# A change to a kernel

A Trainium2 kernel in raw Bass. Each change is traced through the code before it is run; then its result is given, and at the end why.

## The inputs

From the reference program:

~~~python
D_MODEL = 1024
BATCH = 1
SEQ = 1024
DEPTH = 2
CHUNK = 64
Q_BLOCK = 128
F32 = jnp.float32
HEAD_DIM = 64
N_HEADS_SB = 8
N_HEADS_FOX = 8
FORGET_BIAS = 3.0
N_HEADS_DSA = 16
DSA_LATENT = 192
DSA_ROPE = 64
DSA_KEY_DIM = DSA_ROPE + DSA_LATENT
DSA_V_HEAD = 64
IDX_HEADS = 16
IDX_DIM = 64
IDX_TOPK = 256
IDX_SCALE = (IDX_HEADS * IDX_DIM) ** -0.5
ROPE_THETA = 500000.0
D_FF = 2816
CONV_WIDTH = 3
LN_EPS = 1e-5
ALPHA = (2 * DEPTH) ** 0.25
BETA = (8 * DEPTH) ** -0.25
W_IN_AB = 3 * (N_HEADS_SB + N_HEADS_FOX) * HEAD_DIM + N_HEADS_FOX
W_IN_C = N_HEADS_DSA * DSA_KEY_DIM + DSA_ROPE + DSA_LATENT + IDX_HEADS * IDX_DIM + IDX_DIM + IDX_HEADS
kernel_name = 'hybrid_stickbreak_fox_dsa_convffn'
_drawn_inputs = setup_inputs
def setup_inputs(seed: int = 0) -> dict:
    key = jax.random.key(seed)
    ks = jax.random.split(key, 32)
    nrm = lambda k, shape, scale: jax.random.normal(k, shape, F32) * scale
    offsets = jax.random.randint(ks[1], (BATCH, 1), 0, 4096, dtype=jnp.int32)
    positions = (offsets + jnp.arange(SEQ, dtype=jnp.int32)[None, :]).astype(jnp.int32)
    inp = {'x': nrm(ks[0], (BATCH, SEQ, D_MODEL), 1.0), 'positions': positions}
    d_in = D_MODEL ** -0.5
    inp['l0_w_in'] = nrm(ks[2], (D_MODEL, W_IN_AB), d_in)
    inp['l0_b_f'] = FORGET_BIAS + nrm(ks[3], (N_HEADS_FOX,), 0.1)
    inp['l0_w_o'] = nrm(ks[4], (D_MODEL, D_MODEL), d_in * BETA)
    inp['l0_ln1_g'] = 1.0 + nrm(ks[5], (D_MODEL,), 0.02)
    inp['l0_ln1_b'] = nrm(ks[6], (D_MODEL,), 0.02)
    inp['l0_w_up'] = nrm(ks[7], (D_MODEL, 2 * D_FF), d_in)
    inp['l0_conv_w'] = nrm(ks[8], (CONV_WIDTH, D_FF), CONV_WIDTH ** -0.5)
    inp['l0_conv_b'] = nrm(ks[9], (D_FF,), 0.02)
    inp['l0_w_down'] = nrm(ks[10], (D_FF, D_MODEL), D_FF ** -0.5 * BETA)
    inp['l0_ln2_g'] = 1.0 + nrm(ks[11], (D_MODEL,), 0.02)
    inp['l0_ln2_b'] = nrm(ks[12], (D_MODEL,), 0.02)
    inp['l1_w_in'] = nrm(ks[13], (D_MODEL, W_IN_C), d_in)
    inp['l1_w_uv'] = nrm(ks[14], (N_HEADS_DSA, DSA_LATENT, DSA_V_HEAD), DSA_LATENT ** -0.5)
    inp['l1_w_o'] = nrm(ks[15], (N_HEADS_DSA * DSA_V_HEAD, D_MODEL), (N_HEADS_DSA * DSA_V_HEAD) ** -0.5 * BETA)
    inp['l1_ln1_g'] = 1.0 + nrm(ks[16], (D_MODEL,), 0.02)
    inp['l1_ln1_b'] = nrm(ks[17], (D_MODEL,), 0.02)
    inp['l1_w_up'] = nrm(ks[18], (D_MODEL, 2 * D_FF), d_in)
    inp['l1_conv_w'] = nrm(ks[19], (CONV_WIDTH, D_FF), CONV_WIDTH ** -0.5)
    inp['l1_conv_b'] = nrm(ks[20], (D_FF,), 0.02)
    inp['l1_w_down'] = nrm(ks[21], (D_FF, D_MODEL), D_FF ** -0.5 * BETA)
    inp['l1_ln2_g'] = 1.0 + nrm(ks[22], (D_MODEL,), 0.02)
    inp['l1_ln2_b'] = nrm(ks[23], (D_MODEL,), 0.02)
    return inp
def setup_inputs(seed=0):
    import zlib
    import numpy as np
    out = dict(_drawn_inputs(seed))
    spreads = {}
    factors = {'l0_b_f': 64.0,
     'l0_conv_b': 8.0,
     'l0_ln2_g': 2.688,
     'l1_ln1_g': 2.785,
     'l1_ln1_b': 2.782,
     'l1_conv_b': 8.0,
     'l1_ln2_g': 7.971,
     'l1_ln2_b': 8.211}
    for name, (base, spread) in spreads.items():
        noise = np.random.default_rng([zlib.crc32(name.encode()), seed]).standard_normal(out[name].shape)
        drawn = base * np.exp(spread * noise) if base else spread * noise
        out[name] = __import__('jax').numpy.asarray(drawn.astype(out[name].dtype))
    for name, factor in factors.items():
        out[name] = (out[name] * factor).astype(out[name].dtype)
    return out
~~~

## The kernel

This version passes the check below. Parts that the changes do not touch are left out, as marked.

~~~python
import numpy as np
from contextlib import ExitStack
import concourse.bass as bass
from concourse import mybir
F32 = mybir.dt.float32
BF16 = mybir.dt.bfloat16
I32 = mybir.dt.int32
ALU = mybir.AluOpType
ACT = mybir.ActivationFunctionType
AX = mybir.AxisListType
P = 128
D_MODEL = 1024
SEQ = 1024
DEPTH = 2
KT = D_MODEL // P
TB = SEQ // P
HALF = SEQ // 2
CHUNK = 64
HEAD_DIM = 64
N_SB = 8
N_FOX = 8
N_PAIRS = (N_SB + N_FOX) // 2
# ... lines 23 to 29 left out
IDX_SCALE = float(IDX_HEADS * IDX_DIM) ** -0.5
SB_SCALE = float(HEAD_DIM) ** -0.5
# ... lines 32 to 37 left out
MASKED = -1e30
HIDDEN_SCORE = -1e38
TAKEN_SCORE = -3e38
SLOTS = 4
# ... lines 42 to 54 left out
def trailing(pair, slot, kind, prev, lag, after_turn=None):
# ... lines 56 to 62 left out
def wait_if(eng, semaphore, value):
    if not isinstance(value, int) or value > 0:
        eng.wait_ge(semaphore, value)
# ... lines 66 to 73 left out
        self.base, self.used_base = dict(uses), dict(used)
        self.order, self.per_iter = [], {s: 0 for s in range(SLOTS)}
        for slot, _ in pieces:
# ... lines 77 to 90 left out
def program(nc, t_in, out):
    with ExitStack() as ctx:
# ... lines 93 to 99 left out
        class Room:
            def __init__(self, at):
                self.at = at
            def __call__(self, name, shape, dt):
                t = sb(name, shape, dt, self.at)
                self.at += (int(np.prod(shape[1:])) * (2 if dt == BF16 else 4) + 31) // 32 * 32
                return t
# ... lines 107 to 115 left out
        ident = keep("ident", [P, P], F32)
        ident_b = keep("ident_b", [P, P], BF16)
        mask_strict = keep("mask_strict", [P, P], BF16)
        mask_causal = keep("mask_causal", [P, P], BF16)
# ... lines 120 to 126 left out
        tiny = keep("tiny", [P, 8], F32)
        ones = keep("ones", [P, 1], F32)
# ... lines 129 to 133 left out
        xt_hi = wroom("xt_hi", [P, KT, SEQ], BF16)
        xt_lo = wroom("xt_lo", [P, KT, SEQ], BF16)
# ... lines 136 to 138 left out
        ps = ctx.enter_context(nc.psum_tensor("ps", [P, 8, 512], F32))
        def banks(b):
            return ps[:, b:b + 2, :].rearrange("p a n -> p (a n)")
# ... lines 142 to 148 left out
        feed_qkv = Feed(uses, used, lambda n, i: t_in["l0_qkv"][3 * i + n], [(0, 1024), (1, 1024), (2, 1024)],
                        N_PAIRS, counted=False)
# ... lines 151 to 159 left out
        feed_o0 = strips("l0_o", 4, 2)
# ... lines 161 to 175 left out
        def load_first(sp, feed):
            for n in range(len(feed.pieces)):
                if feed.order[n] == 0:
                    load_piece(sp, feed, n, 0)
        def load_rest(sp, feed):
            for n in range(len(feed.pieces)):
                if feed.order[n] > 0:
                    load_piece(sp, feed, n, 0)
            if feed.iters > 1:
                with sp.Fori(1, feed.iters) as i:
                    for n in range(len(feed.pieces)):
                        load_piece(sp, feed, n, i)
        def split_piece(pool, feed, n, i):
            slot, cols = feed.pieces[n]
            pool.wait_ge(w_loaded[slot], 16 * (feed.use(n, i) + 1))
            pool.wait_ge(w_used[slot], feed.used(n, i))
            pool.tensor_tensor(w_hi[slot][:, 0:cols], w_stage[slot][:, 0:cols], ones[:, 0:1].to_broadcast([P, cols]),
                               ALU.mult).then_inc(w_cast[slot], 1)
            pool.wait_ge(w_cast[slot], feed.use(n, i) + 1)
            pool.tensor_tensor(w_lo[slot][:, 0:cols], w_stage[slot][:, 0:cols], w_hi[slot][:, 0:cols],
                               ALU.subtract).then_inc(w_split[slot], 1)
        def split_first(pool, feed, ns=range(SLOTS)):
            for n in range(len(feed.pieces)):
                if feed.order[n] == 0 and feed.slot(n) in ns:
                    split_piece(pool, feed, n, 0)
        def split_rest(pool, feed):
            for n in range(len(feed.pieces)):
                if feed.order[n] > 0:
                    split_piece(pool, feed, n, 0)
            if feed.iters > 1:
                with pool.Fori(1, feed.iters) as i:
                    for n in range(len(feed.pieces)):
                        split_piece(pool, feed, n, i)
        def products(pe, feed, n, i, bank, act_hi, act_lo, k0, k1, first, last):
            slot = feed.slot(n)
            pe.wait_ge(w_split[slot], feed.use(n, i) + 1)
            for k in range(k0, k1):
                wh = w_hi[slot][:, (k - k0) * P:(k - k0 + 1) * P]
                wl = w_lo[slot][:, (k - k0) * P:(k - k0 + 1) * P]
                for m, (w, a) in enumerate(((wh, act_hi), (wh, act_lo), (wl, act_hi))):
                    for h in range(2):
                        mm = pe.matmul(ps[:, bank + h, :], w, a[:, k, h * HALF:(h + 1) * HALF],
                                       start=(first and k == k0 and m == 0),
                                       stop=(last and k == k1 - 1 and m == 2))
            mm.then_inc(w_used[slot], 1)
        def product_part(pe, feed, n, h, ks):
            slot, bank = feed.slot(n), 2 * n
            for k in ks:
                wh, wl = w_hi[slot][:, k * P:(k + 1) * P], w_lo[slot][:, k * P:(k + 1) * P]
                for m, (w, a) in enumerate(((wh, xt_hi), (wh, xt_lo), (wl, xt_hi))):
# ... lines 226 to 239 stand in the diff
        wf_lo = room("wf_lo", [P, KT, 8], BF16)
        gate_b = room("gate_b", [8, 1], F32)
        low = Room(res_at)
        cum_rows = low("cum_rows", [96, SEQ], BF16)
        cum_pick = low("cum_pick", [96, N_FOX, P], BF16)
        gate_x = low("gate_x", [8, SEQ], F32)
        gate_a = low("gate_a", [8, SEQ], F32)
        gate_m = low("gate_m", [8, SEQ], F32)
        gate_c = low("gate_c", [8, SEQ], F32)
        gate_p = low("gate_p", [8, SEQ], BF16)
        tables = nc.dram_tensor("rope_tables", (4, P, SEQ), F32, kind="Internal").ap()
        s_pos, s_wf = sem("pos_loaded"), sem("wf_loaded")
        s_xt = [sem(f"xt_loaded{k}") for k in range(KT)]
        s_xh, s_xl = sem("xt_hi_written"), sem("xt_lo_written")
        s_const = sem("const_step")
# ... lines 255 to 260 stand in the diff
        pi_b = float(np.floor(rest * 2 ** 17) / 2 ** 17)
# ... lines 262 to 392 stand in the diff
        score_z = [low(f"score_z{b}", [P, SEQ], F32) for b in range(2)]
        soft_a = [low(f"soft_a{b}", [P, SEQ], F32) for b in range(2)]
        prob = [low(f"prob{b}", [P, SEQ], F32) for b in range(2)]
        assert low.at <= arena
        room = Room(arena)
        mix_hi = room("mix_hi", [P, KT, SEQ], BF16)
        mix_lo = room("mix_lo", [P, KT, SEQ], BF16)
        prob += [room(f"prob{b}", [P, SEQ], F32) for b in range(2, 4)]
        z_at += [room.at, room.at + 4 * KB]
        score_z += [room(f"score_z{b}", [P, SEQ], F32) for b in range(2, 4)]
# ... lines 403 to 408 stand in the diff
        s_sfree = sem("score_bank_read")
        s_r, s_ab, s_e, s_ln, s_sc, s_sub = [sem(n) for n in
            ("relu_ready", "abs_ready", "exp_ready", "log1p_ready", "suffix_ready", "exponent_ready")]
        s_mx, s_nm, s_ri = sem("max_ready"), sem("neg_max_ready"), sem("inverse_ready")
        s_ph = sem("prob_hi_written")
        s_wsb, s_wfox = sem("sb_weights_ready"), sem("fox_weights_ready")
        s_pv, s_oh, s_ol = sem("pv_ready"), sem("mix_hi_written"), sem("mix_lo_written")
# ... lines 416 to 439 stand in the diff
                    mm.then_inc(s_pj, 1)
        def proj_slot(pe, slot, pair):
            for e, slots in enumerate(half_slots):
                if slot in slots:
                    at, of = slots.index(slot), len(slots)
                    proj_half(pe, e, pair, range((8 * at + of - 1) // of, (8 * at + 8 + of - 1) // of))
        def proj_ends(slot, pair, project, first):
# ... lines 447 to 462 stand in the diff
            if e == 4:
# ... lines 464 to 470 stand in the diff
            wait_if(dve, s_qk, STEPS * (pair - 1) + 8 * (hh + 1))
            dve.wait_ge(s_pjl, 6 * pair + 4)
            rows = slice(hh * HEAD_DIM, (hh + 1) * HEAD_DIM)
            for dst, src in ((q_hi, nq_hi), (q_lo, nq_lo), (k_hi, nk_hi), (k_lo, nk_lo)):
                dve.tensor_copy(dst[rows, :], src[rows, :]).then_inc(s_cur, 1)
        def make_current_v(dve, hh, pair):
            wait_if(dve, s_pv, 4 * (pair - 1) + 2 * (hh + 1))
            dve.wait_ge(s_pjl, 6 * pair + 6)
            cols = slice(hh * HEAD_DIM, (hh + 1) * HEAD_DIM)
            for dst, src in ((v_hi, nv_hi), (v_lo, nv_lo)):
                dve.tensor_copy(dst[:, :, cols], src[:, :, cols]).then_inc(s_curv, 1)
        def batch_list(t):
            i, at = query_block(t), batches_through(t) - (2 if query_block(t) >= 4 else 1)
            if i < 4:
                return [(at, 0, i + 1)]
            return [(at, 0, 4), (at + 1, 4, i - 3)]
        def group_end(t):
            return t % 8 // 4 if t % 4 == 3 else None
        class Turning:
            def __init__(self, tag, prob, parts, pt_hi, pt_lo, group_done):
# ... lines 491 to 493 left out
                self.hi = sem(f"{tag}_turned_hi")
                self.lo = sem(f"{tag}_turned_lo")
                assert BATCHES % 2 == 0
            def turn(self, pe, pair, t, weights, ready, in_parts):
                pe.wait_ge(weights, ready)
                for n, j0, m in batch_list(t):
                    wait_if(pe, self.lo, BATCHES * pair + n - 1)
# ... lines 501 to 527 left out
        parts0 = [[sb(f"prob_{n}{b}", [P, SEQ], BF16, z_at[b] + 2 * KB * a) for a, n in enumerate(("hi", "lo"))]
                  for b in range(4)]
# ... lines 530 to 537 left out
        def pair_tensor(pe, pair, kind, prev, project):
            for slot in slots_of(kind, prev, 5):
                if kind:
# ... lines 541 to 548 left out
                    for c in range(0, n, 512):
# ... lines 550 to 555 left out
                        for m, (a, b) in enumerate(parts):
                            mm = pe.matmul(bank[:, 0:w], a, b, start=(m == 0), stop=(m == 2 and kind == "sb" and not ends))
                        if kind == "fox":
                            mm = pe.matmul(bank[:, 0:w], pick_now[:, hh, :], cum_rows[:, c:c + w],
                                           start=False, stop=not ends)
                        if ends:
                            mask = mask_strict if kind == "sb" else mask_causal
                            mm = pe.matmul(bank[:, w - P:w], ident_b[:, :], mask[:, :], start=False, stop=True)
                    mm.then_inc(s_qk, 1)
                    if project:
                        proj_slot(pe, slot, pair + 1)
                for part, cuts in enumerate((((0, 3), (0, 1)), ((3, TB), (1, TB // 2)))):
# ... lines 568 to 571 left out
                    hh, g = group // 2, group % 2
                    if g == 0 and part == 0:
                        pe.wait_ge(s_curv, 4 * p + 2 * (hh + 1))
                    if part == 0:
                        pe.wait_ge(turning.lo, BATCHES * p + batches_through(4 * group + 3))
                        wait_if(pe, s_ol, 4 * p + group)
                    for j in range(*cuts[g]):
                        qs = max(0, j - 4) * P if g == 0 else j * P
                        ends = j == (TB, TB // 2)[g] - 1
                        for m, (v, pt) in enumerate(((v_hi, pt_hi), (v_lo, pt_hi), (v_hi, pt_lo))):
                            mm = pe.matmul(ps[hh * 64:hh * 64 + 64, 7, qs:512], v[:, j, hh * 64:hh * 64 + 64],
                                           pt[g][:, j, qs:512], start=(j == 0 and m == 0),
                                           stop=(ends and m == 2), skip_group_check=True)
# ... lines 585 to 590 stand in the diff
                    turning.turn(pe, p, t, s_wfox, STEPS * (p - N_SB // 2) + t + 1, True)
        def mix_views(group, pair):
            hh, g = group // 2, group % 2
            rows, cols = slice(hh * 64, hh * 64 + 64), slice((1 - g) * 512, (1 - g) * 512 + 512)
            return mix_hi[rows, pair, cols], mix_lo[rows, pair, cols], ps[rows, 7, :]
        def pair_scalar(act, pair, kind, prev, project):
            own = pair - N_SB // 2
            for slot in slots_of(kind, prev, 5):
                t, n = slot, (query_block(slot) + 1) * P
                for e, p in proj_ends(slot, pair, project, prev is None) if kind else ():
# ... lines 601 to 606 stand in the diff
                    p, group = found
                    hi, _, src = mix_views(group, p)
                    act.wait_ge(s_pv, 4 * p + group + 1)
                    act.activation(hi, src, ACT.Copy).then_inc(s_oh, 1)
                if kind == "sb":
                    act.wait_ge(s_qk, STEPS * pair + t + 1)
                    wait_if(act, s_sub, STEPS * pair + t - 3)
                    act.activation(score_z[t % 4][:, 0:n], banks(2 * (t % 2))[:, 0:n], ACT.Copy,
                                   scale=SB_SCALE).then_inc(s_sfree, 1)
                two_back, p2, t2 = trailing(pair, slot, kind, prev, 2)
                n2 = (query_block(t2) + 1) * P
                if two_back == "fox":
                    act.wait_ge(s_ri, STEPS * (p2 - N_SB // 2) + t2 + 1)
                    wait_if(act, turning.made, turning.prob_free(p2, t2))
                    act.activation(parts0[t2 % 4][0][:, 0:n2], prob[t2 % 4][:, 0:n2], ACT.Copy,
                                   scale=row_inv[:, t2 % 4:t2 % 4 + 1]).then_inc(s_ph, 1)
                if kind == "fox":
                    act.wait_ge(s_nm, STEPS * (pair - N_SB // 2) + t + 1)
# ... lines 625 to 629 left out
                    act.activation(prob[t % 4][:, 0:n], banks(2 * (t % 2))[:, 0:n], ACT.Exp, scale=SB_SCALE,
                                   bias=neg_max[:, t % 4:t % 4 + 1],
# ... lines 632 to 634 left out
                if one_back == "sb":
                    act.wait_ge(s_ab, STEPS * p1 + t1 + 1)
                    act.activation(soft, soft, ACT.Exp, scale=-1.0).then_inc(s_e, 1)
                if two_back == "sb":
                    w = prob[t2 % 4][:, 0:n2]
                    act.wait_ge(s_sub, STEPS * p2 + t2 + 1)
                    act.activation(w, w, ACT.Exp).then_inc(s_wsb, 1)
# ... lines 642 to 701 left out
        def split_qkv_hi(pool, n, pair):
            pool.wait_ge(w_loaded[n], 16 * (feed_qkv.use(n, pair) + 1))
            pool.wait_ge(s_pj, 6 * (pair - 1) + 2 * (n + 1))
            pool.tensor_tensor(w_hi[n][:, :], w_stage[n][:, :], ones[:, 0:1].to_broadcast([P, KT * P]),
                               ALU.mult).then_inc(w_cast[n], 1)
        def split_qkv_lo(pool, n, pair):
            pool.wait_ge(w_cast[n], feed_qkv.use(n, pair) + 1)
            pool.tensor_tensor(w_lo[n][:, :], w_stage[n][:, :], w_hi[n][:, :], ALU.subtract).then_inc(w_split[n], 1)
        def pair_gpsimd_sb(pool, pair):
            for t in range(STEPS):
                n = (query_block(t) + 1) * P
                pool.wait_ge(s_sc, STEPS * pair + t + 1)
                pool.tensor_tensor(prob[t % 4][:, 0:n], score_z[t % 4][:, 0:n], prob[t % 4][:, 0:n],
                                   ALU.subtract).then_inc(s_sub, 1)
                if t == 2:
                    split_qkv_hi(pool, 2, pair + 1)
                elif t == 3:
                    split_qkv_lo(pool, 2, pair + 1)
                elif t in (6, 11):
                    split_qkv_hi(pool, t // 11, pair + 2)
                elif t in (7, 12):
                    split_qkv_lo(pool, t // 12, pair + 2)
        def pick_head(pool, pair, hh):
            if not isinstance(pair, int) or pair > N_SB // 2:
                pool.wait_ge(s_qk, STEPS * (pair - 1) + 8 * (hh + 1))
            pool.tensor_copy(pick_now[:, hh:hh + 1, :],
                             cum_pick[:, bass.ds(2 * (pair - N_SB // 2) + hh, 1), :]).then_inc(s_pick, 1)
        def all_pairs(eng, each):
            first_fox = N_SB // 2
            each(eng, 0, "sb", None, True)
            with eng.Fori(1, first_fox) as pair:
                each(eng, pair, "sb", "sb", True)
            each(eng, first_fox, "fox", "sb", True)
            with eng.Fori(first_fox + 1, N_PAIRS - 1) as pair:
# ... lines 736 to 815 stand in the diff
            body = len(feed.pieces) // pps
            room = Room(free_at)
            yt = [room(f"yt{b}_{tag}", [P, SEQ], F32) for b in range(2)]
# ... lines 819 to 829 left out
            def sync_program(sp):
                if load_x is not None:
                    sp.dma_start(x_res[:, :, :], load_x).then_inc(s_x, 16)
                load_rest(sp, feed)
# ... lines 834 to 844 left out
            def gpsimd_program(pool):
# ... lines 846 to 849 left out
                for b in range(TB):
                    pool.wait_ge(s_g, b + 1)
                    pool.tensor_tensor(x_res[:, b, :], x_res[:, b, :], b_rows[:, :], ALU.add).then_inc(s_b, 1)
# ... lines 853 to 1053 left out
        room = Room(arena)
# ... lines 1055 to 1093 left out
            def _(sp):
                for t, tab in ((0, rope_i), (2, rope_q)):
                    for c in range(2):
                        rows = P if t == 0 else ROPE
                        sp.dma_start(tab[c][0:rows, :], tables[t + c][0:rows, :]).then_inc(s_tl5, 16)
                load_rest(sp, feed_small)
                load_first(sp, feed_qidx)
                load_rest(sp, feed_qidx)
                load_first(sp, feed_q)
            @block.gpsimd
            def _(pool):
                split_rest(pool, feed_small)
                split_first(pool, feed_qidx)
                split_rest(pool, feed_qidx)
                split_first(pool, feed_q)
# ... lines 1109 to 1255 left out
        room = Room(after_score)
# ... lines 1257 to 1297 left out
            def _(pe):
                for r in range(4):
                    products(pe, feed_q, r, 0, 2 * r, xt_hi, xt_lo, 0, KT, True, True)
                with pe.Fori(1, feed_q.iters) as i:
                    for r in range(4):
                        pe.wait_ge(s_cp, 4 * i + r - 3)
                        products(pe, feed_q, r, i, 2 * r, xt_hi, xt_lo, 0, KT, True, True)
# ... lines 1305 to 1372 left out
        room = Room(arena + 8 * KB + 2 * TB * LATENT * 2 + (sum(span) * 2 + 31) // 32 * 32)
# ... lines 1374 to 1601 left out
            def _(pe):
                all_latent_pairs(pe, latent_tensor)
            @block.scalar
            def _(act):
                all_latent_pairs(act, latent_scalar)
            @block.vector
            def _(dve):
                all_latent_pairs(dve, latent_vector)
# ... lines 1610 to 1616 left out
def tiles(w, cols=P):
# ... lines 1618 to 1679 left out
    arrays, t_in = {}, {}
    for name, v in d.items():
        arrays[f"in_{name}"] = v
        t_in[name] = nc.dram_tensor(f"in_{name}", v.shape, mybir.dt.from_np(v.dtype), kind="ExternalInput").ap()
# ... lines 1684 to 1687 left out
~~~

## The check

Each version is built for the chip and then run in the instruction-level simulator with its race detector on. The run must end, and the outputs must be finite and agree with the reference within bounds. A version can fail by a data race, a semaphore race, a deadlock, NaN or inf, wrong values, a read of memory that it has not written, or a refusal by the build. The simulator fills memory that was never written with NaN and refuses most reads of bytes that still belong to an earlier tile.

## Change 1, to the kernel above

~~~diff
--- before.py
+++ after.py
@@ -226,14 +226,32 @@
                     mm = pe.matmul(ps[:, bank + h, :], w, a[:, k, h * HALF:(h + 1) * HALF],
                                    start=(k == 0 and m == 0), stop=(k == KT - 1 and m == 2))
             return mm
+        def phase(sync, gpsimd, tensor, scalar, vector):
+            return dict(sync=sync, gpsimd=gpsimd, tensor=tensor, scalar=scalar, vector=vector)
+        def run_phases(*phases):
+            with nc.Block() as block:
+                @block.sync
+                def _(sp):
+                    for p in phases:
+                        p["sync"](sp)
+                @block.gpsimd
+                def _(pool):
+                    for p in phases:
+                        p["gpsimd"](pool)
+                @block.tensor
+                def _(pe):
+                    for p in phases:
+                        p["tensor"](pe)
+                @block.scalar
+                def _(act):
+                    for p in phases:
+                        p["scalar"](act)
+                @block.vector
+                def _(dve):
+                    for p in phases:
+                        p["vector"](dve)
         room = Room(arena)
         xt_f = room("xt_f", [P, KT, SEQ], F32)
-        pos_i = room("pos_i", [P, SEQ], I32)
-        pos_f = room("pos_f", [P, SEQ], F32)
-        angle = room("angle", [P, SEQ], F32)
-        turns = room("turns", [P, SEQ], F32)
-        rope_c = room("rope_c", [P, SEQ], F32)
-        rope_s = room("rope_s", [P, SEQ], F32)
         rope_rows = room("rope_rows", [P, 4], F32)
         wf_f = room("wf_f", [P, KT, 8], F32)
         wf_hi = room("wf_hi", [P, KT, 8], BF16)
@@ -255,6 +273,7 @@
         s_wfh, s_wfl = sem("wf_hi_written"), sem("wf_lo_written")
         s_tab, s_sin, s_tabst = sem("table_step"), sem("table_sin"), sem("table_stored")
         s_gmm, s_gact, s_gdve = sem("gate_product"), sem("gate_act"), sem("gate_dve")
+        CONST_STEPS, GATE_STEPS = 14, 10
         inv_2pi = float(np.float32(1 / (2 * np.pi)))
         pi_a = 6.28125
         rest = 2 * np.pi - pi_a
@@ -262,131 +281,92 @@
         pi_c = float(np.float32(rest - pi_b))
         magic = 1.5 * 2 ** 23
         pi_max = 3.1415925
-        with nc.Block() as block:
-            @block.sync
-            def _(sp):
-                sp.dma_start(pos_i[:, :], t_in["positions"]).then_inc(s_pos, 16)
-                sp.dma_start(rope_rows[:, :], t_in["rope_rows"]).then_inc(s_pos, 16)
-                for k in range(0, KT, 2):
-                    sp.dma_start(xt_f[:, k, :], t_in["xt"][:, k, :]).then_inc(s_xt[k], 16)
-                load_first(sp, feed_qkv)
-                for t in range(2):
-                    for c in range(2):
-                        sp.wait_ge(s_tab, 11 * t + (10 if c == 0 else 11))
-                        sp.dma_start(tables[2 * t + c], (rope_c if c == 0 else rope_s)[:, :]).then_inc(s_tabst, 16)
-                sp.wait_ge(s_tabst, 64)
-            @block.scalar
-            def _(act):
-                act.dma_start(wf_f[:, :, :], t_in["l0_wf"]).then_inc(s_wf, 16)
-                act.dma_start(gate_b[:, :], t_in["l0_bf"]).then_inc(s_wf, 16)
-                for k in range(1, KT, 2):
-                    act.dma_start(xt_f[:, k, :], t_in["xt"][:, k, :]).then_inc(s_xt[k], 16)
-                for t in range(2):
-                    act.wait_ge(s_tab, 11 * t + 8)
-                    if t:
-                        act.wait_ge(s_tabst, 32)
-                    act.activation(rope_s[:, :], angle[:, :], ACT.Sin).then_inc(s_sin, 1)
-                    act.activation(rope_c[:, :], angle[:, :], ACT.Sin, scale=0.5).then_inc(s_sin, 1)
-                for k in range(KT):
-                    act.wait_ge(s_xt[k], 16)
-                    act.activation(xt_hi[:, k, :], xt_f[:, k, :], ACT.Copy).then_inc(s_xh, 1)
-                act.preload_act_table_set("natural_log_exp_and_others")
-                act.wait_ge(s_gmm, 1)
-                act.wait_ge(s_wf, 32)
-                act.activation(gate_x[:, :], banks(0)[0:8, :], ACT.Identity, bias=gate_b[:, 0:1]).then_inc(s_gact, 1)
-                act.wait_ge(s_gact, 1)
-                act.activation(gate_a[:, :], gate_x[:, :], ACT.Abs).then_inc(s_gact, 1)
-                act.wait_ge(s_gact, 2)
-                act.activation(gate_a[:, :], gate_a[:, :], ACT.Exp, scale=-1.0).then_inc(s_gact, 1)
-                act.wait_ge(s_gact, 3)
-                act.activation(gate_a[:, :], gate_a[:, :], ACT.Ln, bias=1.0).then_inc(s_gact, 1)
-            @block.gpsimd
-            def _(pool):
-                steps = 0
-                def done(ins):
-                    nonlocal steps
-                    steps += 1
-                    ins.then_inc(s_const, 1)
-                done(pool.memset(ident[:, :], 0.0))
-                done(pool.memset(ident_b[:, :], 0.0))
-                done(pool.memset(mask_strict[:, :], 0.0))
-                done(pool.memset(mask_causal[:, :], 0.0))
-                done(pool.memset(cum_pick[:, :, :], 0.0))
-                done(pool.memset(cum_rows[:, :], 0.0))
-                done(pool.memset(ones[:, :], 1.0))
-                pool.wait_ge(s_const, 7)
-                for m in (ident, ident_b):
-                    done(pool.affine_select(out=m[:, :], in_=m[:, :], compare_op=ALU.not_equal, fill=1.0,
-                                            base=0, pattern=[[-1, P]], channel_multiplier=1))
-                done(pool.affine_select(out=mask_strict[:, :], in_=mask_strict[:, :], compare_op=ALU.is_gt,
-                                        fill=MASKED, base=0, pattern=[[-1, P]], channel_multiplier=1))
-                done(pool.affine_select(out=mask_causal[:, :], in_=mask_causal[:, :], compare_op=ALU.is_ge,
-                                        fill=MASKED, base=0, pattern=[[-1, P]], channel_multiplier=1))
-                for r in range(3):
-                    done(pool.affine_select(out=cum_pick[:, :, :], in_=cum_pick[:, :, :],
-                                            compare_op=ALU.not_equal, fill=-1.0 / SB_SCALE, base=-32 * r,
-                                            pattern=[[-1, N_FOX], [0, P]], channel_multiplier=1))
-                    pool.wait_ge(s_const, steps)
-                pool.wait_ge(s_wf, 32)
-                pool.tensor_copy(wf_hi[:, :, :], wf_f[:, :, :]).then_inc(s_wfh, 1)
-                pool.wait_ge(s_wfh, 1)
-                pool.tensor_tensor(wf_lo[:, :, :], wf_f[:, :, :], wf_hi[:, :, :], ALU.subtract).then_inc(s_wfl, 1)
-                split_piece(pool, feed_qkv, 0, 0)
-                split_piece(pool, feed_qkv, 1, 0)
-                split_piece(pool, feed_qkv, 2, 0)
-            @block.tensor
-            def _(pe):
-                pe.wait_ge(s_wfl, 1)
-                for k in range(KT):
-                    pe.wait_ge(s_xl, k + 1)
-                    for h in range(2):
-                        for m, (w, a) in enumerate(((wf_hi, xt_hi), (wf_hi, xt_lo), (wf_lo, xt_hi))):
-                            mm = pe.matmul(ps[0:8, h, :], w[:, k, :], a[:, k, h * HALF:(h + 1) * HALF],
-                                           start=(k == 0 and m == 0), stop=(k == KT - 1 and m == 2))
-                mm.then_inc(s_gmm, 1)
-            @block.vector
-            def _(dve):
-                dve.wait_ge(s_pos, 32)
-                step = 0
-                def then(ins):
-                    nonlocal step
-                    step += 1
-                    ins.then_inc(s_tab, 1)
-                    dve.wait_ge(s_tab, step)
-                for t in range(2):
-                    if t == 0:
-                        then(dve.tensor_copy(pos_f[:, :], pos_i[:, :]))
-                    else:
-                        then(dve.tensor_copy(tiny[:, 0:1], rope_rows[:, 0:1]))
-                    then(dve.tensor_scalar(angle[:, :], pos_f[:, :], rope_rows[:, 2 * t:2 * t + 1], None, ALU.mult))
-                    then(dve.tensor_scalar(turns[:, :], angle[:, :], inv_2pi, magic, ALU.mult, ALU.add))
-                    then(dve.tensor_scalar(turns[:, :], turns[:, :], -magic, None, ALU.add))
-                    for c in (pi_a, pi_b, pi_c):
-                        then(dve.scalar_tensor_tensor(angle[:, :], turns[:, :], -c, angle[:, :], ALU.mult, ALU.add))
-                    then(dve.tensor_scalar(angle[:, :], angle[:, :], pi_max, -pi_max, ALU.min, ALU.max))
-                    dve.wait_ge(s_sin, 2 * t + 2)
-                    then(dve.tensor_tensor(rope_c[:, :], rope_c[:, :], rope_c[:, :], ALU.mult))
-                    then(dve.tensor_scalar(rope_c[:, :], rope_c[:, :], -2.0, 1.0, ALU.mult, ALU.add))
-                    then(dve.tensor_scalar(rope_s[:, :], rope_s[:, :], rope_rows[:, 2 * t + 1:2 * t + 2], None, ALU.mult))
-                for k in range(KT):
-                    dve.wait_ge(s_xh, k + 1)
-                    dve.tensor_tensor(xt_lo[:, k, :], xt_f[:, k, :], xt_hi[:, k, :], ALU.subtract).then_inc(s_xl, 1)
-                gstep = 0
-                def gthen(ins):
-                    nonlocal gstep
-                    gstep += 1
-                    ins.then_inc(s_gdve, 1)
-                    dve.wait_ge(s_gdve, gstep)
-                dve.wait_ge(s_gact, 1)
-                gthen(dve.tensor_scalar(gate_m[:, :], gate_x[:, :], 0.0, None, ALU.min))
-                dve.wait_ge(s_gact, 4)
-                gthen(dve.tensor_tensor_scan(gate_c[:, :], gate_m[:, :], gate_a[:, :], 0.0, ALU.add, ALU.subtract))
-                dve.wait_ge(s_const, 6)
-                for r in range(3):
-                    gthen(dve.tensor_copy(gate_p[:, :], gate_c[:, :]))
-                    gthen(dve.tensor_copy(cum_rows[32 * r:32 * r + 8, :], gate_p[:, :]))
-                    if r < 2:
-                        gthen(dve.tensor_tensor(gate_c[:, :], gate_c[:, :], gate_p[:, :], ALU.subtract))
+        def start_sync(sp):
+            for k in range(0, KT, 2):
+                sp.dma_start(xt_f[:, k, :], t_in["xt"][:, k, :]).then_inc(s_xt[k], 16)
+            load_first(sp, feed_qkv)
+            sp.dma_start(pos_i[:, :], t_in["positions"]).then_inc(s_pos, 16)
+            sp.dma_start(rope_rows[:, :], t_in["rope_rows"]).then_inc(s_pos, 16)
+        def start_scalar(act):
+            act.dma_start(wf_f[:, :, :], t_in["l0_wf"]).then_inc(s_wf, 16)
+            act.dma_start(gate_b[:, :], t_in["l0_bf"]).then_inc(s_wf, 16)
+            for k in range(1, KT, 2):
+                act.dma_start(xt_f[:, k, :], t_in["xt"][:, k, :]).then_inc(s_xt[k], 16)
+            for k in range(KT):
+                act.wait_ge(s_xt[k], 16)
+                act.activation(xt_hi[:, k, :], xt_f[:, k, :], ACT.Copy).then_inc(s_xh, 1)
+            act.preload_act_table_set("natural_log_exp_and_others")
+            act.wait_ge(s_gmm, 1)
+            act.wait_ge(s_wf, 32)
+            act.activation(gate_x[:, :], banks(0)[0:8, :], ACT.Identity, bias=gate_b[:, 0:1]).then_inc(s_gact, 1)
+            act.wait_ge(s_gact, 1)
+            act.activation(gate_a[:, :], gate_x[:, :], ACT.Abs).then_inc(s_gact, 1)
+            act.wait_ge(s_gact, 2)
+            act.activation(gate_a[:, :], gate_a[:, :], ACT.Exp, scale=-1.0).then_inc(s_gact, 1)
+            act.wait_ge(s_gact, 3)
+            act.activation(gate_a[:, :], gate_a[:, :], ACT.Ln, bias=1.0).then_inc(s_gact, 1)
+        def start_gpsimd(pool):
+            steps = 0
+            def done(ins):
+                nonlocal steps
+                steps += 1
+                ins.then_inc(s_const, 1)
+            done(pool.memset(ident[:, :], 0.0))
+            done(pool.memset(ident_b[:, :], 0.0))
+            done(pool.memset(mask_strict[:, :], 0.0))
+            done(pool.memset(mask_causal[:, :], 0.0))
+            done(pool.memset(cum_pick[:, :, :], 0.0))
+            done(pool.memset(cum_rows[:, :], 0.0))
+            done(pool.memset(ones[:, :], 1.0))
+            pool.wait_ge(s_const, 7)
+            for m in (ident, ident_b):
+                done(pool.affine_select(out=m[:, :], in_=m[:, :], compare_op=ALU.not_equal, fill=1.0,
+                                        base=0, pattern=[[-1, P]], channel_multiplier=1))
+            done(pool.affine_select(out=mask_strict[:, :], in_=mask_strict[:, :], compare_op=ALU.is_gt,
+                                    fill=MASKED, base=0, pattern=[[-1, P]], channel_multiplier=1))
+            done(pool.affine_select(out=mask_causal[:, :], in_=mask_causal[:, :], compare_op=ALU.is_ge,
+                                    fill=MASKED, base=0, pattern=[[-1, P]], channel_multiplier=1))
+            for r in range(3):
+                done(pool.affine_select(out=cum_pick[:, :, :], in_=cum_pick[:, :, :],
+                                        compare_op=ALU.not_equal, fill=-1.0 / SB_SCALE, base=-32 * r,
+                                        pattern=[[-1, N_FOX], [0, P]], channel_multiplier=1))
+                pool.wait_ge(s_const, steps)
+            pool.wait_ge(s_wf, 32)
+            pool.tensor_copy(wf_hi[:, :, :], wf_f[:, :, :]).then_inc(s_wfh, 1)
+            pool.wait_ge(s_wfh, 1)
+            pool.tensor_tensor(wf_lo[:, :, :], wf_f[:, :, :], wf_hi[:, :, :], ALU.subtract).then_inc(s_wfl, 1)
+            split_piece(pool, feed_qkv, 0, 0)
+            split_piece(pool, feed_qkv, 1, 0)
+            split_piece(pool, feed_qkv, 2, 0)
+        def start_tensor(pe):
+            pe.wait_ge(s_wfl, 1)
+            for k in range(KT):
+                pe.wait_ge(s_xl, k + 1)
+                for h in range(2):
+                    for m, (w, a) in enumerate(((wf_hi, xt_hi), (wf_hi, xt_lo), (wf_lo, xt_hi))):
+                        mm = pe.matmul(ps[0:8, h, :], w[:, k, :], a[:, k, h * HALF:(h + 1) * HALF],
+                                       start=(k == 0 and m == 0), stop=(k == KT - 1 and m == 2))
+            mm.then_inc(s_gmm, 1)
+        def start_vector(dve):
+            for k in range(KT):
+                dve.wait_ge(s_xh, k + 1)
+                dve.tensor_tensor(xt_lo[:, k, :], xt_f[:, k, :], xt_hi[:, k, :], ALU.subtract).then_inc(s_xl, 1)
+            gstep = 0
+            def gthen(ins):
+                nonlocal gstep
+                gstep += 1
+                ins.then_inc(s_gdve, 1)
+                dve.wait_ge(s_gdve, gstep)
+            dve.wait_ge(s_gact, 1)
+            gthen(dve.tensor_scalar(gate_m[:, :], gate_x[:, :], 0.0, None, ALU.min))
+            dve.wait_ge(s_gact, 4)
+            gthen(dve.tensor_tensor_scan(gate_c[:, :], gate_m[:, :], gate_a[:, :], 0.0, ALU.add, ALU.subtract))
+            dve.wait_ge(s_const, 6)
+            for r in range(3):
+                gthen(dve.tensor_copy(gate_p[:, :], gate_c[:, :]))
+                gthen(dve.tensor_copy(cum_rows[32 * r:32 * r + 8, :], gate_p[:, :]))
+                if r < 2:
+                    gthen(dve.tensor_tensor(gate_c[:, :], gate_c[:, :], gate_p[:, :], ALU.subtract))
         low = Room(res_at + 4 * KB)
         pick_now = low("pick_now", [96, 2, P], BF16)
         z_at = [low.at, low.at + 4 * KB]
@@ -403,6 +383,10 @@
         q_hi, q_lo, k_hi, k_lo = [room(n, [P, SEQ], BF16) for n in ("q_hi", "q_lo", "k_hi", "k_lo")]
         nq_hi, nq_lo, nk_hi, nk_lo = [room(n, [P, SEQ], BF16) for n in ("nq_hi", "nq_lo", "nk_hi", "nk_lo")]
         v_hi, v_lo, nv_hi, nv_lo = [room(n, [P, TB, P], BF16) for n in ("v_hi", "v_lo", "nv_hi", "nv_lo")]
+        scratch = Room(room.at)
+        pos_i = scratch("pos_i", [P, SEQ], I32)
+        pos_f, angle, turns, rope_c, rope_s = [scratch(n, [P, SEQ], F32) for n in
+            ("pos_f", "angle", "turns", "rope_c", "rope_s")]
         pt_hi = [room("pt_hi0", [P, TB, 512], BF16), room("pt_hi1", [P, TB // 2, 512], BF16)]
         pt_lo = [room("pt_lo0", [P, TB, 512], BF16), room("pt_lo1", [P, TB // 2, 512], BF16)]
         s_qk = sem("scores_ready")
@@ -416,24 +400,28 @@
         s_pj, s_pjh, s_pjl = sem("projected"), sem("proj_hi_written"), sem("proj_lo_written")
         s_cur, s_curv, s_pick = sem("qk_current"), sem("v_current"), sem("pick_current")
         half_slots = [(0, 1), (2, 3, 4), (5, 6, 7), (8, 9), (10, 11, 12), (13, 14, 15)]
+        def proj_bank(e, pair):
+            return 2 + e if isinstance(pair, int) and pair == 0 else 4
         def proj_half(pe, e, pair, units):
-            n = e // 2
+            n, bank = e // 2, proj_bank(e, pair)
+            first = isinstance(pair, int) and pair == 0
             for u in units:
                 if u == 0:
                     if e % 2 == 0:
                         pe.wait_ge(w_split[n], feed_qkv.use(n, pair) + 1)
-                    wait_if(pe, s_pjl, 6 * pair + e)
+                    if not first:
+                        pe.wait_ge(s_pjl, 6 * pair + e)
                 if e < 4:
                     h = e % 2
                     wh, wl = w_hi[n][:, u * P:(u + 1) * P], w_lo[n][:, u * P:(u + 1) * P]
                     for m, (w, a) in enumerate(((wh, xt_hi), (wh, xt_lo), (wl, xt_hi))):
-                        mm = pe.matmul(ps[:, 4, :], w, a[:, u, h * HALF:(h + 1) * HALF],
+                        mm = pe.matmul(ps[:, bank, :], w, a[:, u, h * HALF:(h + 1) * HALF],
                                        start=(u == 0 and m == 0), stop=(u == KT - 1 and m == 2))
                 else:
                     b = 4 * (e - 4) + u // 2
                     for k in range(u % 2 * 4, u % 2 * 4 + 4):
                         for m, (a, w) in enumerate(((xt_hi, w_hi), (xt_lo, w_hi), (xt_hi, w_lo))):
-                            mm = pe.matmul(ps[:, 4, b % 4 * P:(b % 4 + 1) * P], a[:, k, b * P:(b + 1) * P],
+                            mm = pe.matmul(ps[:, bank, b % 4 * P:(b % 4 + 1) * P], a[:, k, b * P:(b + 1) * P],
                                            w[n][:, k * P:(k + 1) * P],
                                            start=(k == 0 and m == 0), stop=(k == KT - 1 and m == 2))
                 if u == 7:
@@ -447,16 +435,16 @@
             if slot == 0 and not first:
                 return [(5, pair)]
             return [(e, pair + 1) for e, slots in enumerate(half_slots) if project and slots[-1] + 1 == slot]
-        def proj_dst(e):
+        def proj_dst(e, pair):
             if e < 4:
                 hi, lo = ((nq_hi, nq_lo), (nk_hi, nk_lo))[e // 2]
                 cols = slice(e % 2 * HALF, (e % 2 + 1) * HALF)
-                return hi[:, cols], lo[:, cols], ps[:, 4, :]
+                return hi[:, cols], lo[:, cols], ps[:, proj_bank(e, pair), :]
             hv = e - 4
             return (nv_hi[:, 4 * hv:4 * hv + 4, :], nv_lo[:, 4 * hv:4 * hv + 4, :],
-                    ps[:, 4, :].rearrange("p (b n) -> p b n", b=4))
+                    ps[:, proj_bank(e, pair), :].rearrange("p (b n) -> p b n", b=4))
         def proj_evac_hi(act, e, pair):
-            hi, _, src = proj_dst(e)
+            hi, _, src = proj_dst(e, pair)
             act.wait_ge(s_pj, 6 * pair + e + 1)
             if e == 0:
                 wait_if(act, s_cur, 8 * pair)
@@ -464,7 +452,7 @@
                 wait_if(act, s_curv, 4 * pair)
             act.activation(hi, src, ACT.Copy).then_inc(s_pjh, 1)
         def proj_evac_lo(dve, e, pair):
-            hi, lo, src = proj_dst(e)
+            hi, lo, src = proj_dst(e, pair)
             dve.wait_ge(s_pjh, 6 * pair + e + 1)
             dve.tensor_tensor(lo, src, hi, ALU.subtract).then_inc(s_pjl, 1)
         def make_current_qk(dve, hh, pair):
@@ -585,6 +573,8 @@
                     if part == 1:
                         mm.then_inc(s_pv, 1)
                 kind_then, p, t = trailing(pair, slot, kind, prev, None, 0)
+                if prev is None and kind_then and t == 0:
+                    pe.wait_ge(s_pjl, 6)
                 if kind_then == "sb":
                     turning.turn(pe, p, t, s_wsb, STEPS * p + t + 1, False)
                 elif kind_then == "fox":
@@ -601,6 +591,8 @@
                     proj_evac_hi(act, e, p)
                 turned, p, at = trailing(pair, slot, kind, prev, None, 1)
                 if turned:
+                    if prev is None and at == 0:
+                        act.wait_ge(s_tabst, 64)
                     turning.write_hi(act, p, at)
                 found = group_in(slot, 4, pair, kind, prev)
                 if found:
@@ -736,80 +728,102 @@
                 each(eng, pair, "fox", "fox", True)
             each(eng, N_PAIRS - 1, "fox", "fox", False)
             each(eng, N_PAIRS, None, "fox", False)
-        with nc.Block() as block:
-            @block.sync
-            def _(sp):
-                load_rest(sp, feed_qkv)
-                load_first(sp, feed_o0)
-            @block.gpsimd
-            def _(pool):
+        def rotary_angles(dve, t):
+            def then(ins, step):
+                ins.then_inc(s_tab, 1)
+                dve.wait_ge(s_tab, 11 * t + step)
+            if t == 0:
+                dve.wait_ge(s_pos, 32)
+                then(dve.tensor_copy(pos_f[:, :], pos_i[:, :]), 1)
+            else:
+                then(dve.tensor_copy(tiny[:, 0:1], rope_rows[:, 0:1]), 1)
+            then(dve.tensor_scalar(angle[:, :], pos_f[:, :], rope_rows[:, 2 * t:2 * t + 1], None, ALU.mult), 2)
+            then(dve.tensor_scalar(turns[:, :], angle[:, :], inv_2pi, magic, ALU.mult, ALU.add), 3)
+            then(dve.tensor_scalar(turns[:, :], turns[:, :], -magic, None, ALU.add), 4)
+            for n, c in enumerate((pi_a, pi_b, pi_c)):
+                then(dve.scalar_tensor_tensor(angle[:, :], turns[:, :], -c, angle[:, :], ALU.mult, ALU.add), 5 + n)
+            then(dve.tensor_scalar(angle[:, :], angle[:, :], pi_max, -pi_max, ALU.min, ALU.max), 8)
+        def rotary_sines(act, t):
+            act.wait_ge(s_tab, 11 * t + 8)
+            if t:
+                act.wait_ge(s_tabst, 32)
+            act.activation(rope_s[:, :], angle[:, :], ACT.Sin).then_inc(s_sin, 1)
+            act.activation(rope_c[:, :], angle[:, :], ACT.Sin, scale=0.5).then_inc(s_sin, 1)
+        def rotary_finish(dve, t):
+            dve.wait_ge(s_sin, 2 * t + 2)
+            dve.tensor_tensor(rope_c[:, :], rope_c[:, :], rope_c[:, :], ALU.mult).then_inc(s_tab, 1)
+            dve.wait_ge(s_tab, 11 * t + 9)
+            dve.tensor_scalar(rope_c[:, :], rope_c[:, :], -2.0, 1.0, ALU.mult, ALU.add).then_inc(s_tab, 1)
+            dve.tensor_scalar(rope_s[:, :], rope_s[:, :], rope_rows[:, 2 * t + 1:2 * t + 2], None,
+                              ALU.mult).then_inc(s_tab, 1)
+        def rotary_store(act, t):
+            act.wait_ge(s_tab, 11 * t + 11)
+            for c, tab in enumerate((rope_c, rope_s)):
+                act.dma_start(tables[2 * t + c], tab[:, :]).then_inc(s_tabst, 16)
+        def heads_sync(sp):
+            load_rest(sp, feed_qkv)
+            load_first(sp, feed_o0)
+            sp.wait_ge(s_tabst, 64)
+        def heads_gpsimd(pool):
+            for n in range(2):
+                split_qkv_hi(pool, n, 1)
+                split_qkv_lo(pool, n, 1)
+            for hh in range(2):
+                pick_head(pool, N_SB // 2, hh)
+            with pool.Fori(0, N_SB // 2) as pair:
+                pair_gpsimd_sb(pool, pair)
+            with pool.Fori(N_SB // 2, N_PAIRS - 2) as pair:
+                split_qkv_hi(pool, 2, pair + 1)
+                split_qkv_lo(pool, 2, pair + 1)
                 for n in range(2):
-                    split_qkv_hi(pool, n, 1)
-                    split_qkv_lo(pool, n, 1)
-                for hh in range(2):
-                    pick_head(pool, N_SB // 2, hh)
-                with pool.Fori(0, N_SB // 2) as pair:
-                    pair_gpsimd_sb(pool, pair)
-                with pool.Fori(N_SB // 2, N_PAIRS - 2) as pair:
-                    split_qkv_hi(pool, 2, pair + 1)
-                    split_qkv_lo(pool, 2, pair + 1)
-                    for n in range(2):
-                        split_qkv_hi(pool, n, pair + 2)
-                        split_qkv_lo(pool, n, pair + 2)
-                        pick_head(pool, pair + 1, n)
-                split_qkv_hi(pool, 2, N_PAIRS - 1)
-                split_qkv_lo(pool, 2, N_PAIRS - 1)
-                for hh in range(2):
-                    pick_head(pool, N_PAIRS - 1, hh)
-                split_first(pool, feed_o0, (3,))
-                pool.wait_ge(s_pj, 6 * N_PAIRS)
-                split_first(pool, feed_o0, (0, 1, 2))
-            @block.tensor
-            def _(pe):
-                for e in range(6):
-                    proj_half(pe, e, 0, range(8))
-                all_pairs(pe, pair_tensor)
-            @block.scalar
-            def _(act):
-                act.preload_act_table_set("natural_log_exp_and_others")
-                for e in range(6):
-                    proj_evac_hi(act, e, 0)
-                all_pairs(act, pair_scalar)
-            @block.vector
-            def _(dve):
-                for e in range(4):
-                    proj_evac_lo(dve, e, 0)
-                for hh in range(2):
-                    make_current_qk(dve, hh, 0)
-                for e in range(4, 6):
-                    proj_evac_lo(dve, e, 0)
-                for hh in range(2):
-                    make_current_v(dve, hh, 0)
-                all_pairs(dve, pair_vector)
-        def phase(sync, gpsimd, tensor, scalar, vector):
-            return dict(sync=sync, gpsimd=gpsimd, tensor=tensor, scalar=scalar, vector=vector)
-        def run_phases(*phases):
-            with nc.Block() as block:
-                @block.sync
-                def _(sp):
-                    for p in phases:
-                        p["sync"](sp)
-                @block.gpsimd
-                def _(pool):
-                    for p in phases:
-                        p["gpsimd"](pool)
-                @block.tensor
-                def _(pe):
-                    for p in phases:
-                        p["tensor"](pe)
-                @block.scalar
-                def _(act):
-                    for p in phases:
-                        p["scalar"](act)
-                @block.vector
-                def _(dve):
-                    for p in phases:
-                        p["vector"](dve)
+                    split_qkv_hi(pool, n, pair + 2)
+                    split_qkv_lo(pool, n, pair + 2)
+                    pick_head(pool, pair + 1, n)
+            split_qkv_hi(pool, 2, N_PAIRS - 1)
+            split_qkv_lo(pool, 2, N_PAIRS - 1)
+            for hh in range(2):
+                pick_head(pool, N_PAIRS - 1, hh)
+            split_first(pool, feed_o0, (3,))
+            pool.wait_ge(s_pj, 6 * N_PAIRS)
+            split_first(pool, feed_o0, (0, 1, 2))
+        def heads_tensor(pe):
+            for e in range(6):
+                proj_half(pe, e, 0, range(8))
+            pe.wait_ge(s_gact, 1)
+            pe.wait_ge(s_gdve, GATE_STEPS)
+            pe.wait_ge(s_const, CONST_STEPS)
+            all_pairs(pe, pair_tensor)
+        def heads_scalar(act):
+            rotary_sines(act, 0)
+            proj_evac_hi(act, 0, 0)
+            proj_evac_hi(act, 1, 0)
+            rotary_store(act, 0)
+            proj_evac_hi(act, 2, 0)
+            rotary_sines(act, 1)
+            proj_evac_hi(act, 3, 0)
+            act.preload_act_table_set("natural_log_exp_and_others")
+            proj_evac_hi(act, 4, 0)
+            rotary_store(act, 1)
+            proj_evac_hi(act, 5, 0)
+            all_pairs(act, pair_scalar)
+        def heads_vector(dve):
+            rotary_angles(dve, 0)
+            proj_evac_lo(dve, 0, 0)
+            proj_evac_lo(dve, 1, 0)
+            rotary_finish(dve, 0)
+            proj_evac_lo(dve, 2, 0)
+            rotary_angles(dve, 1)
+            proj_evac_lo(dve, 3, 0)
+            for hh in range(2):
+                make_current_qk(dve, hh, 0)
+            rotary_finish(dve, 1)
+            proj_evac_lo(dve, 4, 0)
+            proj_evac_lo(dve, 5, 0)
+            for hh in range(2):
+                make_current_v(dve, hh, 0)
+            all_pairs(dve, pair_vector)
+        run_phases(phase(start_sync, start_gpsimd, start_tensor, start_scalar, start_vector),
+                   phase(heads_sync, heads_gpsimd, heads_tensor, heads_scalar, heads_vector))
         def back_and_norm(tag, feed, act_hi, act_lo, cuts, names, free_at, next_feed, load_x=None, final=None,
                           after=None, meanwhile=None):
             pps = len(cuts)
~~~

### Trace

**Step 1, the hunks.**
- `phase` and `run_phases` move up. The six rotary buffers leave the first arena room, so `rope_rows`, `wf_*` and `gate_b` move down to just after `xt_f`.
- `CONST_STEPS, GATE_STEPS = 14, 10` are new names.
- The first Block becomes `start_*` functions. The rotary work leaves them, and the position loads go last on sync.
- `scratch = Room(room.at)` puts `pos_i`, `pos_f`, `angle`, `turns`, `rope_c`, `rope_s` over `pt_hi`/`pt_lo`.
- `proj_bank` sends pair 0 to banks 2 to 7, without the `s_pjl` wait. `proj_dst` follows.
- `pair_tensor` gains a wait on `s_pjl` 6, and `pair_scalar` a wait on `s_tabst` 64.
- The second Block becomes `rotary_*` and `heads_*`. Both phases now run in one Block, so the barrier between them is gone.

**Step 2, counts.** `done` runs 7 memsets, 2 identity selects, 2 masks and 3 picks, which is 14. `gthen` runs 2 + 3·2 + 2 = 10. Both constants match.

**Step 3, rotary semaphores.** For t=0, `rotary_angles` takes `s_tab` to 8 and `rotary_finish` adds 3, giving 11. For t=1 the values are 19 and 22. ScalarE waits for 8, 11, 19 and 22. `s_tabst` reaches 32 after the first two stores, and only those two DMAs are then in flight, so 32 means both are complete. The final 64 is complete in the same way.

Could the interleave deadlock? ScalarE does sines 0, evac 0, evac 1, then store 0, which needs VectorE's `evac_lo` 0, 1 and finish 0. Those need `s_pjh` 1, 2 and `s_sin` 2, all issued earlier on ScalarE. Evac 2 precedes sines 1, and angles 1 needs only `s_pjh` 3. Finish 1 follows `s_sin` 4. Store 1 comes after evac 4, while VectorE reaches finish 1 needing no more than `s_pjh` 4. No cycle appears.

**Step 4, overwrites within rotary.** Does angles 1 overwrite `angle` while sines 0 reads it? `dve.wait_ge(s_sin, 2)` in finish 0 comes first. Sines 1 overwrites `rope_s` and `rope_c` only after `s_tabst` 32. Both are ordered. `rope_rows` arrives under `s_pos` 32.

**Step 5, PSUM.** The gate product uses banks 0 and 1. Projections e=0..5 use banks 2..7, one each, so ScalarE and VectorE read a bank that TensorE has left. The first scores in banks 0 and 1 come after `pe.wait_ge(s_gact, 1)`, that is, after the gate read. Banks 2 and 3 return for slot 1. The current q/k copies wait for `s_pjl` 4, but the line where PE waits for them is left out. Bank 4 for pair 1 waits `s_pjl` 6. Turning is held by the added `pe.wait_ge(s_pjl, 6)`, and bank 7 comes after turning. VectorE and ScalarE reads of one bank are chained by `s_pjh`.

**Step 6, scratch against pt.** Scratch is six 4 KiB buffers, 24 KiB. `pt_hi` is 8+4 KiB and `pt_lo` the same, 24 KiB in total. The first ScalarE write into pt follows `act.wait_ge(s_tabst, 64)`. The low part subtracts the high part; its code is left out. q, k and v lie below scratch.

**Step 7, arena overlaps now that no barrier stands.** `xt_f` covers arena to +32 KiB, exactly `mix_hi` and `mix_lo`. These are written after pv, which follows all of VectorE's `xt_lo` work through the projections. `prob2` begins at +32 KiB, over `rope_rows`, `wf_f`, `wf_hi`, `wf_lo` and `gate_b`. The last read of `rope_rows` is in finish 1, and ScalarE's store 1 waits `s_tab` 22 before it enters `all_pairs`. TensorE reads `wf_hi` and `wf_lo` itself before it releases scores, and its `s_wfl` wait covers GpSimd's reads of `wf_f`. `nq_hi` and its neighbours begin beyond +48 KiB, clear of `xt_f`.

**Step 8, the low room.** In the start phase, `low = Room(res_at)` gives `cum_rows` 1024·2 = 2048 bytes and `cum_pick` 8·128·2 = 2048 bytes. So `gate_x` occupies `res_at + 4096` to `res_at + 8192` on partitions 0 to 7. The later line `low = Room(res_at + 4 * KB)` is followed by `pick_now`, 2·128·2 = 512 bytes on partitions 0 to 95. `pick_now` therefore lies on the first 512 bytes of `gate_x`. Score buffers from +4608 overlap the gate buffers too, but their writers follow `s_qk`, which follows the `s_gdve` 10 wait on TensorE.

Who writes `pick_now`? GpSimd, in `pick_head(pool, N_SB // 2, hh)`. With pair = 4 the test `pair > N_SB // 2` is false, so it has no wait of its own. What lies before it on GpSimd? `split_qkv_hi(pool, 0, 1)` waits `s_pj` 2, and n=1 waits `s_pj` 4; both also wait `w_loaded`. `s_pj` 4 means projections e=0..3 have finished.

Do those projections imply that `gate_x` is dead? For pair 0, `proj_half` waits only `w_split`, since the `s_pjl` wait is skipped and the banks are separate. TensorE's `s_gact` and `s_gdve` waits stand after all six projections. Before them TensorE has waited only `s_wfl` and `s_xl`, which precede the gate activations. The old code had the Block end here.

**Step 9, following that to an outcome.** ScalarE writes `gate_x` after `s_gmm`, then reads it in the Abs; VectorE reads it in `gate_m`. Neither signals anything that GpSimd or TensorE awaits before `pick_head`. Could the DMA side carry an order? `load_piece` is left out, but the weight stream concerns stage slots, and nothing printed ties it to the gate. The Trainium skill (Trainium Architecture — The Big Picture) states that engines run in parallel and synchronize only through semaphores. So the GpSimd write of `pick_now` is unordered with ScalarE's write and both reads of `gate_x`. If GpSimd writes early, ScalarE can also destroy the picks.

In time, roughly 96 matmuls of 512 columns separate `s_gmm` from `s_pj` 4, so values would probably come out right. Only a detector that works on ordering catches this.

**Step 10, rest of GpSimd.** `cum_pick` is finished on GpSimd by `pool.wait_ge(s_const, steps)`. `split_qkv_hi` overwrites `w_hi` after `s_pj`, covering the matmul reads.

**Step 11, weighing.** The counts, the rotary chain and the printed PSUM waits hold. The single fault found is `pick_now` over `gate_x` after the barrier's removal; it is missing an order on every schedule. The forecast is a data race, with some room for a detector that judges by time.

Verdict before the run: it fails with a data race (chance of passing: 22 in 100).

### Result

The version failed with a data race.

~~~text
RaceCondition: Single-core race (core 0)
WRITE(pick_now_90) without proper synchronization with prior op READ(gate_x_85) which is Activation instruction #16, but this WRITE is only synchronized with Activation instructions through #14.
Prior Instruction I-4133 : ACT Activation wait:S[gate_act]>=1 out=[dt.float32@gate_a_86_set:[[1024, 8], [1, 1024]]] in=[dt.float32@gate_x_85_set:[[1024, 8], [1, 1024]], 0, 1, 0] func=ActivationFunctionType.Abs  update:S[gate_act]++1
Current Instruction I-251 :  PL TensorCopy out=[dt.bfloat16@pick_now_90_set:[[256, 96], [1, 128]]] in=[dt.bfloat16@cum_pick_84_set:[[1024, 96], [1, 128]]]  update:S[pick_current]++1
~~~

## Trying a fix

Step 8 found it: the message's write is `pick_head` on GpSimd (I-251), its read the Abs of `gate_x` (I-4133, Activation #16, beyond the covered #14). GpSimd needs a wait on `s_gdve` 10 before the first picks; moving `pick_now` would need a new space total.

~~~diff
--- before.py
+++ after.py
@@ -769,4 +769,5 @@
                 split_qkv_hi(pool, n, 1)
                 split_qkv_lo(pool, n, 1)
+            pool.wait_ge(s_gdve, GATE_STEPS)
             for hh in range(2):
                 pick_head(pool, N_SB // 2, hh)
~~~

VectorE reads `gate_x` in its first gate step and waits for `s_gact` 4 before its second, so `s_gdve` 10 puts the write of `gate_x`, the Abs and `gate_m` before both picks. The gate chain needs from GpSimd only `s_wfl` and `s_const`, signalled earlier, so no deadlock arises. The remaining risk is another order lost with the barrier, perhaps resting on left-out waits of TensorE or of the turning code. Chance of passing: 80 in 100.

The patched version passed the check.

The run confirms the race is gone and that no other fault shows in the check; the patched version was not run on a chip. The wait cures the fault and keeps both phases in one Block. "needs a wait on `s_gdve` 10" asks too much: `s_gdve` 2 would do, since VectorE's second gate step already follows `s_gact` 4. What it gives up is picks made before the gate chain ends. Moving the gate buffers off `pick_now` is another place to mend.

## Why change 1 failed

The deciding rule is the message's own: a write to shared bytes by one engine has to be ordered after another engine's earlier reads, by a chain of semaphore waits or by a barrier. In the passing kernel the end of the first `nc.Block()` protected these bytes; `run_phases` puts both phases in one Block and leaves no such end between them.

The Trainium skill's architecture page calls unsynced concurrent access a real hazard, so the chip is unguarded too; whether values would go wrong was not run.

The trace in hindsight. The forecast was right. Step 8 decided it by laying `pick_now` on `gate_x` in bytes and finding nothing ahead of the copy that follows the gate reads; step 9 carried it to the Abs. Recounted and holding: 14 const steps, 10 gate steps, 24 KiB of scratch, and 4 × 8 × 3 = 96 matmuls. Steps 5, 6 and 9 lean partly on left-out lines: PE's wait for the current q/k, the low-part code of turning, and `load_piece`. The message settles the last, since it shows no order through the DMA side. The pass of the patched version settles, for the check, the doubts on banks, scratch and the arena. Step 9's view of the likely values remains a guess.

To carry over. When two Blocks are merged into one, list every pair of accesses from the two phases that touch the same bytes and of which at least one is a write, and every pair by two different engines in one PSUM bank and quadrant, reads included. For each, find the order that replaces the lost barrier: a chain of waits, direct or through other engines, that ends before the later access, another such barrier, an explicit drain between two compute accesses of one engine, or the program order of one engine where that is enough.
